# A change to a kernel

A Trainium2 kernel in Tile for eight cores. Each change is traced through the code before it is run; then its result is given, and at the end why.

## The inputs

From the reference program:

~~~python
D_MODEL = 2048
BATCH = 1
SEQ = 256
DEPTH = 1
MEM_LEN = 256
EPS = 1e-6
GLA_HEADS = 4
GLA_DK = D_MODEL // (4 * GLA_HEADS)
GLA_DV = D_MODEL // (2 * GLA_HEADS)
GLA_GATE_RANK = 16
GLA_TAU = 16.0
GLA_CHUNK = 64
SG_GROUPS = 4
SG_DIM = D_MODEL // (2 * SG_GROUPS)
SG_CHUNK = 128
XA_HEADS = 4
XA_DIM = D_MODEL // (2 * XA_HEADS)
BRANCH_W = D_MODEL // 2
N_BRANCH = 3
D_FF = 256 * ((8 * D_MODEL // 3 + 255) // 256)
IN_SPLITS = (GLA_HEADS * GLA_DK,
             GLA_HEADS * GLA_DK,
             GLA_HEADS * GLA_DV,
             GLA_HEADS * GLA_DV,
             GLA_GATE_RANK,
             SG_GROUPS * SG_DIM,
             SG_GROUPS * SG_DIM,
             XA_HEADS * XA_DIM,
             N_BRANCH * D_MODEL)
IN_WIDTH = 12304
kernel_name = "hybrid_gla_gmlp_memxattn_macaron"
_first_inputs = setup_float32
_narrow_inputs = setup_float32
~~~

The reference program's inputs, by name, type and shape, before any split over the cores:

~~~text
x: bfloat16 [1, 256, 2048]
mem: bfloat16 [1, 256, 2048]
ffn1_norm: bfloat16 [1, 2048]
ffn1_w_gate: bfloat16 [1, 2048, 5632]
ffn1_w_up: bfloat16 [1, 2048, 5632]
ffn1_w_down: bfloat16 [1, 5632, 2048]
mix_norm: bfloat16 [1, 2048]
mem_norm: bfloat16 [1, 2048]
w_in: bfloat16 [1, 2048, 12304]
gla_w_gate_up: bfloat16 [1, 16, 512]
gla_gate_bias: bfloat16 [1, 512]
gla_out_norm: bfloat16 [1, 4, 256]
sg_ln_g: bfloat16 [1, 4, 256]
sg_ln_b: bfloat16 [1, 4, 256]
sg_w_s: bfloat16 [1, 4, 128, 128]
sg_b_s: bfloat16 [1, 4, 128]
w_kv_mem: bfloat16 [1, 2048, 2048]
w_branch: bfloat16 [1, 3, 1024, 2048]
w_out: bfloat16 [1, 2048, 2048]
ffn2_norm: bfloat16 [1, 2048]
ffn2_w_gate: bfloat16 [1, 2048, 5632]
ffn2_w_up: bfloat16 [1, 2048, 5632]
ffn2_w_down: bfloat16 [1, 5632, 2048]
final_norm: bfloat16 [2048]
~~~

## The kernel

This version passes the check below. Parts that the changes do not touch are left out, as marked.

~~~python
import numpy as np
import concourse.bass as bass
from concourse import mybir
ALL = ("core_a", "core_b", "hbm")
HEAD = ("core_a", "core_b")
def input_shard_spec():
    return {
        "ffn1_w_gate": (None, None, ALL),
        "ffn1_w_up": (None, None, ALL),
        "ffn1_w_down": (None, ALL, None),
        "ffn2_w_gate": (None, None, ALL),
        "ffn2_w_up": (None, None, ALL),
        "ffn2_w_down": (None, ALL, None),
        "mix_norm": (None, ALL),
        "ffn2_norm": (None, ALL),
        "w_branch": (None, None, None, ALL),
        "w_out": (None, None, ALL),
        "gla_w_gate_up": (None, None, HEAD),
        "gla_gate_bias": (None, HEAD),
        "gla_out_norm": (None, HEAD, "hbm"),
        "sg_ln_g": (None, HEAD, None),
        "sg_ln_b": (None, HEAD, None),
# ... lines 23 to 25 left out
BF = mybir.dt.bfloat16
F32 = mybir.dt.float32
OP = mybir.AluOpType
AF = mybir.ActivationFunctionType
AX = mybir.AxisListType
G8 = [list(range(8))]
EPS = 1e-6
I32 = mybir.dt.int32
KO = [0, 2, 4, 6, 8, 10, 12, 14, 1, 3, 5, 7, 9, 11, 13, 15]
def kernel(tc, ins, outs):
    nc = tc.nc
    V, S, T, P, Y = nc.vector, nc.scalar, nc.tensor, nc.gpsimd, nc.sync
    out = outs[0][0]
    pid = nc.partition_id()
    head = pid // 2
    half = pid % 2
    with (
        tc.sbuf_pool(name="cst", bufs=1) as cst,
        tc.sbuf_pool(name="wts", bufs=1) as wts,
        tc.sbuf_pool(name="act", bufs=1) as act,
        tc.sbuf_pool(name="tmp", bufs=2) as tmp,
        tc.psum_pool(name="ps", bufs=6) as ps,
        tc.psum_pool(name="pt", bufs=2) as pt,
    ):
        nstream = [0]
        def acc():
            return ps.tile([128, 512], F32, name="acc", tag="acc")
        def tp(shape, dt):
            return pt.tile(shape, dt, name="tp", tag="tp")
        def xchg(kind, dst, src, pat, **kw):
            nstream[0] += 1
            with tc.collective(replica_groups=G8, shared_outs=[dst], sems=1, stream=f"x{nstream[0]}") as cc:
                (r,) = cc.sems
                inc = cc.remote_dma_broadcast_einops(dst, src, remote_sem=r, **{kind: pat}, **kw)
                cc.wait_inc(r, inc, acquire=[dst])
        chain = []
        L = {}
        held = {}
        depth = [8]
        def after(d, other):
            tc.add_manual_dep(d.ins, other.ins.name, mybir.DependencyInfo(mybir.DependencyClass.Sync, mybir.DependencyReason.DATA), reason="pace")
        def load(dst, src):
            d = Y.dma_start(out=dst, in_=src)
            if len(chain) >= depth[0]:
                after(d, chain[-depth[0]])
            chain.append(d)
            return d
        def small(dst, src):
            return P.dma_start(out=dst, in_=src)
# ... lines 75 to 85 left out
        ident = cst.tile([128, 128], BF, name="ident")
        load(ident[:], ident_d[:])
        xsb = act.tile([128, 2, 2048], BF, name="xs", tag="s4")
        xs = [xsb[:, i, :] for i in range(2)]
        def load_x(j):
            for i in range(2):
                load(xs[i][:, 1024 * j:1024 * j + 1024], ins["x"][0, 128 * i:128 * i + 128, 1024 * j:1024 * j + 1024])
        load_x(0)
        vr1 = cst.tile([16, 128], BF, name="vr1")
        S.dma_start(out=vr1[:], in_=ins["ffn1_norm"][0].rearrange("(r c) -> r c", c=128))
        identf = cst.tile([128, 128], F32, name="identf")
        V.tensor_copy(identf[:], ident[:])
        vr = cst.tile([48, 128], BF, name="vr")
        V.memset(vr[:], 0.0)
        small(vr[16:32, :], ins["mem_norm"][0].rearrange("(r c) -> r c", c=128))
        small(vr[32:34, :], ins["mix_norm"][0].rearrange("(r c) -> r c", c=128))
        small(vr[34:36, :], ins["ffn2_norm"][0].rearrange("(r c) -> r c", c=128))
        small(vr[36:37, :], ins["gla_gate_bias"][0].rearrange("(r c) -> r c", c=128))
        small(vr[37:38, :], ins["gla_out_norm"][0])
        small(vr[38:39, :], ins["sg_b_s"][0])
        pack = cst.tile([128, 256], F32, name="pack")
        mask = pack[:, 0:128]
        blk = pack[:, 128:256]
        ones = cst.tile([128, 128], BF, name="ones")
        V.memset(ones[:], 1.0)
        onesf = cst.tile([128, 128], F32, name="onesf")
        V.memset(onesf[:], 1.0)
        scan1 = cst.tile([128, 256], F32, name="scan1")
        V.memset(scan1[:], 1.0)
        pwm = acc()
        for _ in range(6):
            T.matmul(pwm[:], ones[:], scan1[:].bitcast(BF), start=True, stop=True)
        vec = cst.tile([128, 48], F32, name="vec")
        vecb = cst.tile([128, 48], BF, name="vecb")
        def wtile(shape, name, off):
            return wts.tile(shape, BF, name=name, offset=off)
        def load_gu(n, groups, step, also=lambda k0: None):
            sg = ins[f"ffn{n}_w_gate"][0].rearrange("(k p) f -> p k f", p=128)
            su = ins[f"ffn{n}_w_up"][0].rearrange("(k p) f -> p k f", p=128)
            ks, k0 = [], 0
            for g in groups:
                w = wtile([128, g, 1408], f"wgu{n}_{k0}", 2816 * k0)
                a = KO[k0] if step == 2 else k0
                sl = slice(a, a + step * (g - 1) + 1, step)
                d = load(w[:, :, 0:704], sg[:, sl, :])
                L[f"gu{n}_{k0}b"] = load(w[:, :, 704:1408], su[:, sl, :])
                L[f"gu{n}_{k0}"] = d
                ks += [w[:, j, :] for j in range(g)]
                k0 += g
                also(k0)
            return ks
        def load_d(n):
            src = ins[f"ffn{n}_w_down"][0]
            wd = []
            for j in range(5):
                w = wtile([128, 2048], f"wd{n}_{j}", 45056 + 4096 * j)
                load(w[:], src[128 * j:128 * j + 128, :])
                wd.append(w)
            w0 = wtile([128, 1024], f"wd{n}_5", 45056 + 4096 * 5)
            for u in range(2):
                (Y.dma_start if u == 0 else load)(w0[64 * u:64 * u + 64, :], src[640:704, 1024 * u:1024 * u + 1024])
            return wd, w0
        def rstd_of(dst, *parts):
            n = dst.shape[-1]
            vh = tmp.tile([128, 4], F32, name="nvh")[:, 0:n]
            yi = tmp.tile([128, 4], I32, name="nyi")[:, 0:n]
            y = tmp.tile([128, 4], F32, name="ny")[:, 0:n]
            w = tmp.tile([128, 4], F32, name="nw")[:, 0:n]
# ... lines 154 to 169 left out
        def diag(rc):
            dg = tmp.tile([128, 256], F32, name="dg", tag="sg")
            for i in range(2):
                V.tensor_scalar(dg[:, 128 * i:128 * i + 128], identf[:], rc[:, i:i + 1], None, op0=OP.mult)
            return dg
        def gain_T(src, dst, gcol, i, j, parts):
            def tr(p, c, n):
                for m in range(n):
                    a = 8 * j + c + m
                    T.transpose(p[:, m, :], src[i][:, 128 * a:128 * a + 128], ident[:])
# ... lines 180 to 182 left out
            for c, n, e, big in parts:
                if big == "share":
                    p = whole[:, c:c + n, :]
                else:
                    t = ps.tile([128, n, 128], BF, name="acc", tag="acc") if big else tp([128, n, 128], BF)
# ... lines 188 to 193 left out
                else:
                    for m in range(n):
                        S.activation(o[:, m, :], p[:, m, :], AF.Copy, scale=vec[:, gcol + a + m:gcol + a + m + 1])
        def tok_ss(src, name):
            ss = act.tile([128, 2], F32, name=f"ss_{name}")
            junk = act.tile([128, 2048], BF, name="junk", tag="mga0")
            for i in range(2):
                S.activation(junk[:], src[i][:], AF.Square, accum_out=ss[:, i:i + 1])
            return ss
        def tok_rstd(ss, name):
            rc = act.tile([128, 2], F32, name=f"rc_{name}")
            rstd_of(rc[:], (ss[:], 1.0 / 2048, EPS))
            return rc, diag(rc)
        def tok_bc(dg, name, tag="rbx"):
            p = tp([128, 256], F32)
            T.matmul(p[:], onesf[:], dg[:], start=True, stop=True)
            rb = act.tile([128, 256], F32, name=f"rb_{name}", tag=tag)
            S.copy(rb[:], p[:])
            return rb
        def ffn(wg, wd, wd0, ks, rhs, rb, rc2, hook, lead=0):
            banks = [acc() for _ in range(6)]
            def dst(m):
                return banks[m // 2][:, 256 * (m % 2):256 * (m % 2) + 256]
            def mm(i, m, t=None):
                o = 640 if m == 10 else 128 * (m // 2) + 768 * (m % 2)
                d, b = (dst(m), rhs(ks[i])) if t is None else (dst(m)[:, 128 * t:128 * t + 128], rhs(ks[i], t))
                T.matmul(d, wg[i][:, o:o + 128], b, start=(i == 0 and m % 2 == 0 and t != 1), stop=(i == 15 and (m % 2 == 1 or m == 10)), skip_group_check=True)
# ... lines 221 to 243 left out
            hT = act.tile([128, 5, 256], BF, name="hT", tag="hT")
            h0 = act.tile([128, 256], BF, name="h0", tag="h0")
            sg0 = act.tile([64, 256], F32, name="sg0", tag="sg0")
            rbv = None
            for m in (5, 0, 1, 2, 3, 4):
# ... lines 249 to 254 left out
                sg = sg0 if m == 5 else tmp.tile([128, 256], F32, name="sg", tag="sg")
                V.tensor_tensor(sg[0:pr, :], banks[m][0:pr, 0:256], rbv[0:pr, :], op=OP.mult)
                S.activation(sg[0:pr, :], sg[0:pr, :], AF.Silu)
                if m == 5:
                    continue
                lo = banks[m - 1][64:128, 256:512] if m else banks[5][64:128, 0:256]
                V.tensor_tensor(hT[0:64, m, :], sg[0:64, :], lo, op=OP.mult)
                V.tensor_tensor(hT[64:128, m, :], sg[64:128, :], banks[m][0:64, 256:512], op=OP.mult)
            for u in range(2):
                V.tensor_tensor(h0[64 * u:64 * u + 64, :], sg0[:], banks[4][64:128, 256:512], op=OP.mult)
            hook("h", 0)
            for hf in range(2):
                part = act.tile([128, 2048], BF, name=f"part{hf}", tag=f"part{hf}")
                tl = slice(128 * hf, 128 * hf + 128)
                cols = [(512 * n, 512) for n in range(4)]
                if hf and lead:
                    cols[3:] = [(1536, 256), (1792, 256)]
                N = len(cols)
                pd = [acc() for _ in range(N)]
                five = [(n, 5) for n in (0, 2, 1, 3, 4)[0:N]]
                if hf:
# ... lines 276 to 282 left out
                for x, (n, k) in enumerate(seq):
                    lo, w = cols[n]
                    if k == 5:
                        u = lo // 1024
                        T.matmul(pd[n][:, 0:w], h0[64 * u:64 * u + 64, tl], wd0[64 * u:64 * u + 64, lo - 1024 * u:lo - 1024 * u + w], start=(first[n] == 5), stop=(end[n] == 5))
                    else:
                        T.matmul(pd[n][:, 0:w], hT[:, k, tl], wd[k][:, lo:lo + w], start=(first[n] == k), stop=(end[n] == k))
                    if k == end[n]:
                        o = part[:, lo:lo + w]
                        sc = rc2[:, hf:hf + 1]
                        if n % 2:
                            last = S.activation(o, pd[n][:, 0:w], AF.Copy, scale=sc)
                        else:
                            last = V.tensor_scalar(o, pd[n][:, 0:w], sc, None, op0=OP.mult)
                        held["part"] = part
                        hook(f"d{hf}", n)
                    hook(f"s{hf}", x)
                yield part, last
        with tc.manual_schedule(engines={mybir.EngineType.PE, mybir.EngineType.SP, mybir.EngineType.DVE, mybir.EngineType.Activation}):
            ms = [act.tile([128, 2048], BF, name=f"ms{i}", tag=f"ms{i}") for i in range(2)]
            pair = cst.tile([8, 128], F32, name="pair")
            def also(k0):
                if k0 == 6:
                    load_x(1)
                if k0 == 8:
                    load(pack[:], pack_d[:])
                    Y.dma_start(out=pair[:], in_=pair_d[bass.ds(head, 1), :, :].rearrange("a r p -> (a r) p"))
            wg1 = load_gu(1, [1, 1, 2, 2, 2, 2, 2, 2, 2], 1, also)
            depth[0] = 3
            wd1, wd01 = load_d(1)
            for i in range(2):
                load(ms[i][:], ins["mem"][0, 128 * i:128 * i + 128, :])
            xo = act.tile([128, 2, 256], BF, name="xo")
            Y.dma_start(out=xo[:], in_=ins["x"][0].rearrange("(i p) f -> p i f", p=128)[:, :, bass.ds(pid * 256, 256)])
            gu = cst.tile([16, 128], BF, name="gu")
            small(gu[:], ins["gla_w_gate_up"][0])
            lng1 = cst.tile([1, 2, 256], BF, name="lng1")
            small(lng1[:, 0, :], ins["sg_ln_g"][0])
            small(lng1[:, 1, :], ins["sg_ln_b"][0])
            ws = cst.tile([128, 128], BF, name="ws")
            small(ws[:], ins["sg_w_s"][0, 0])
            fg8 = cst.tile([8, 256], BF, name="fg8")
            small(fg8[:], ins["final_norm"].rearrange("(b f) -> b f", b=8))
            sel8 = cst.tile([8, 128], F32, name="sel8")
            small(sel8[:], sel8_d[:])
            win = ins["w_in"][0].rearrange("(k p) f -> p k f", p=128)
            wkv_s = ins["w_kv_mem"][0].rearrange("(k p) f -> p k f", p=128)
            wkv = wtile([128, 16, 384], "wkv", 15872)
            for j in range(2):
                load(wkv[:, 8 * j:8 * j + 8, 0:256], wkv_s[:, 8 * j:8 * j + 8, bass.ds(head * 256, 256)])
            for j in range(2):
                load(wkv[:, 8 * j:8 * j + 8, 256:384], wkv_s[:, 8 * j:8 * j + 8, bass.ds(pid * 128 + 1024, 128)])
            wk = wtile([128, 16, 128], "wk", 0)
            wv = wtile([128, 16, 144], "wv", 8192)
            wr = wtile([128, 16, 128], "wr", 28160)
            def load_h(dst, off, name):
                for j in range(2):
                    d = load(dst[:, 8 * j:8 * j + 8, :], win[:, 8 * j:8 * j + 8, bass.ds(off, 128)])
                    L[f"{name}{j}"] = d
            load_h(wv[:, :, 0:128], pid * 128 + 1024, "wv")
            load(wv[:, :, 128:144], win[:, :, 3072:3088])
            load_h(wk, head * 128 + half * 512, "wk")
            wxq = wtile([128, 16, 256], "wxq", 33792)
            for j in range(2):
                d = load(wxq[:, 8 * j:8 * j + 8, :], win[:, 8 * j:8 * j + 8, bass.ds(head * 256 + 5136, 256)])
                L[f"wxq{j}"] = d
            load_h(wr, pid * 128 + 2048, "wr")
            wsg = wtile([128, 16, 512], "wsg", 69632)
            for j in range(2):
                L[f"wsg{j}"] = load(wsg[:, 8 * j:8 * j + 8, 0:256], win[:, 8 * j:8 * j + 8, bass.ds(head * 256 + 3088, 256)])
                load(wsg[:, 8 * j:8 * j + 8, 256:512], win[:, 8 * j:8 * j + 8, bass.ds(head * 256 + 4112, 256)])
            wga = wtile([128, 16, 768], "wga", 45056)
            for i in (2, 1, 0):
                for j in range(2):
                    L[f"wga{i}{j}"] = load(wga[:, 8 * j:8 * j + 8, 256 * i:256 * i + 256], win[:, 8 * j:8 * j + 8, bass.ds(pid * 256 + (6160 + 2048 * i), 256)])
            wb = wtile([128, 24, 256], "wb", 16896)
            wbs = ins["w_branch"][0].rearrange("b (k p) f -> p b k f", p=128)
            for i in (2, 0, 1):
                L[f"wb{i}"] = load(wb[:, 8 * i:8 * i + 8, :], wbs[:, i])
            wo = wtile([128, 16, 256], "wo", 33792)
            wos = ins["w_out"][0].rearrange("(k p) f -> p k f", p=128)
            for j in range(2):
                L[f"wo{j}"] = load(wo[:, 8 * j:8 * j + 8, :], wos[:, 8 * j:8 * j + 8, :])
            wg2 = load_gu(2, [2] * 8, 1)
            wd2, wd02 = load_d(2)
            xT = act.tile([128, 16, 256], BF, name="xT", tag="s8c")
            pv = tp([128, 16], BF)
            T.transpose(pv[:], vr1[:], ident[0:16, 0:16])
            V.tensor_copy(vecb[:, 0:16], pv[:])
            V.tensor_copy(vec[:, 0:16], pv[:])
            for c, e, big in ((0, "V", False), (4, "S", True)):
                for i in range(2):
                    gain_T(xs, xT, 0, i, 0, [(c, 4, e, big)])
            ssx = act.tile([128, 2, 2], F32, name="ssx")
            rcxh = act.tile([128, 2], F32, name="rcxh")
            def x_ss(j):
                junk = act.tile([128, 2048], BF, name="junk", tag="mga0")
                for i in range(2):
                    S.activation(junk[:, 0:1024], xs[i][:, 1024 * j:1024 * j + 1024], AF.Square, accum_out=ssx[:, j, i:i + 1])
            def x_rest(i):
                if i == 0:
                    x_ss(1)
                gain_T(xs, xT, 0, i, 1, [(0, 5, "V", False), (5, 3, "S", False)])
            def x_norm():
                ss = act.tile([128, 2], F32, name="ss_x")
                V.tensor_tensor(ss[:], ssx[:, 0, :], ssx[:, 1, :], op=OP.add)
                rcx, held["dgx"] = tok_rstd(ss, "x")
                V.tensor_scalar(rcxh[:], rcx[:], 0.5, None, op0=OP.mult)
            x_ss(0)
            wsT = cst.tile([128, 128], BF, name="wsT")
            bsh = cst.tile([128, 1], F32, name="bsh")
            ngb = cst.tile([128, 1], F32, name="ngb")
            lngb = cst.tile([128, 2, 256], F32, name="lngb")
            fgb = cst.tile([128, 256], F32, name="fgb")
            def setup(n):
                if n == 0:
                    pv = tp([128, 48], BF)
                    T.transpose(pv[:], vr[:], ident[0:48, 0:48])
                    V.tensor_copy(vec[:, 16:48], pv[:, 16:48])
                    V.tensor_copy(vecb[:, 16:48], pv[:, 16:48])
                if n == 1:
                    pw = tp([128, 128], BF)
                    T.transpose(pw[:], ws[:], ident[:])
                    V.scalar_tensor_tensor(wsT[:], pw[:], 0.5, mask, op0=OP.mult, op1=OP.mult)
                    V.tensor_scalar(bsh[:], vec[:, 38:39], 0.5, None, op0=OP.mult)
                    V.tensor_scalar(ngb[:], vec[:, 36:37], -1.0, None, op0=OP.mult)
                if n == 2:
                    pl = tp([128, 512], F32)
                    T.matmul(pl[:], ones[0:1, :], lng1[:].rearrange("a b c -> a (b c)"), start=True, stop=True)
                    S.copy(lngb[:].rearrange("p a b -> p (a b)"), pl[:])
            def setup_final():
                sel8b = cst.tile([8, 128], BF, name="sel8b")
                V.tensor_copy(sel8b[:], sel8[:])
                pf = tp([128, 256], F32)
                T.matmul(pf[:], sel8b[:], fg8[:], start=True, stop=True)
                S.copy(fgb[:], pf[:])
            def hook1(w, i):
                if w == "k" and 5 <= i <= 6:
# ... lines 421 to 425 left out
                if (w, i) == ("h", 0):
                    held["m"] = tok_ss(ms, "m")
                if (w, i) == ("s1", 22):
                    held["m"] = tok_rstd(held["m"], "m")
                if (w, i) == ("s0", 23):
                    held["mT"] = act.tile([128, 16, 256], BF, name="mT", tag="s8c")
                at = (("s0", 23), ("s1", 4), ("s1", 9), ("s1", 18))
                if (w, i) in at:
                    j = at.index((w, i))
                    gain_T(ms, held["mT"], 16, j // 2, j % 2, [(0, 5, "V", "share"), (5, 3, "S", "share")])
            rsb = []
            for hf, (part, last) in enumerate(ffn(wg1, wd1, wd01, list(range(16)), lambda k: xT[:, k, :], lambda: tok_bc(held["dgx"], "x"), rcxh, hook1)):
                rb_ = act.tile([128, 8, 256], BF, name=f"rs{hf}", tag=f"rs{hf}")
                xchg("rearrange", rb_[:], part[:].rearrange("p (s f) -> p s f", s=8), "R P S F -> S P R F")
                rsb.append(rb_)
            after(L["wk0"], last)
            mT = held["mT"]
            rcm, dgm = held["m"]
            px1 = [acc() for _ in range(2)]
            def fold(hf, c):
                d = px1[c][:, 128 * hf:128 * hf + 128]
                T.matmul(d, xo[:, hf, 128 * c:128 * c + 128], ident[:], start=True, stop=False)
                for r in range(8):
                    T.matmul(d, rsb[hf][:, r, 128 * c:128 * c + 128], ident[:], start=False, stop=(r == 7))
            def gather_x():
                return act.tile([128, 2, 8, 256], BF, name="ag_x", tag="s4")
            def send_x(g, n, hg):
                xchg("repeat", g[:, n], hg[:], "R p f -> S p R f")
            def sumsq(parts, name):
                p = tp([128, 256], F32)
                for lo, n, tiles in parts:
                    for c in range(2):
                        T.matmul(p[:, lo:lo + n], ones[:], tiles[c], start=(c == 0), stop=(c == 1))
                row = act.tile([1, 256], F32, name=f"row_{name}", tag="row")
                held["row"] = S.copy(row[:], p[0:1, :])
                rows = act.tile([8, 256], F32, name=f"rows_{name}", tag="rows")
                xchg("repeat", rows[:], row[:], "R p f -> S (R p) f")
                return rows
            def rstd_cols(rows, name):
                pc = tp([128, 2], F32)
                for i in range(2):
                    T.matmul(pc[:, i:i + 1], rows[:, 128 * i:128 * i + 128], onesf[0:8, 0:1], start=True, stop=True)
                rc = act.tile([128, 2], F32, name=f"rc_{name}")
                rstd_of(rc[:], (pc[:], 1.0 / 2048, EPS))
                return rc, diag(rc)
            fold(0, 0)
            fold(0, 1)
            kTm = act.tile([128, 2, 256], BF, name="kTm")
            kTl = act.tile([128, 2, 256], BF, name="kTl")
            pks = []
            def mem_k(c):
                pk = acc()[:, 0:256]
                for k in range(16):
                    T.matmul(pk, wkv[:, k, 128 * c:128 * c + 128], mT[:, k, :], start=(k == 0), stop=(k == 15))
                pks.append(pk)
            mem_k(0)
            rbm = tok_bc(dgm, "m", "rb_o")
            x1 = act.tile([128, 2, 256], F32, name="x1")
            x1g = act.tile([128, 2, 256], F32, name="x1g")
            xgb = gather_x()
            xg = [xgb[:, c] for c in range(2)]
            sqs = []
            for c in range(2):
                fold(1, c)
                hg = act.tile([128, 256], BF, name=f"hg{c}", tag=f"hg{c}")
                held["hg"] = V.tensor_scalar(hg[:], px1[c][:, 0:256], vec[:, 32 + c:33 + c], None, op0=OP.mult)
                send_x(xgb, c, hg)
                sq = tmp.tile([128, 256], BF, name="sq", tag="sqb")
                S.activation(sq[:], px1[c][:, 0:256], AF.Square)
                sqs.append(sq[:])
                S.copy(x1[:, c, :], px1[c][:, 0:256])
                V.tensor_scalar(x1g[:, c, :], x1[:, c, :], vec[:, 34 + c:35 + c], None, op0=OP.mult)
            mem_k(1)
            rows1 = sumsq([(0, 256, sqs)], "x1")
            after(L["wk1"], held["row"])
            for c in range(2):
                kf = tmp.tile([128, 256], F32, name="kf", tag="sg")
                V.tensor_tensor(kf[:], pks[c], rbm[:], op=OP.mult)
                V.tensor_copy(kTm[:, c, :], kf[:])
                V.tensor_tensor(kTl[:, c, :], kf[:], kTm[:, c, :], op=OP.subtract)
            vms = act.tile([128, 2, 128], BF, name="vms")
            for i in range(2):
                pvm = acc()[:, 0:128]
                for k in range(16):
                    T.matmul(pvm, mT[:, k, 128 * i:128 * i + 128], wkv[:, k, 256:384], start=(k == 0), stop=(k == 15))
                S.activation(vms[:, i, :], pvm, AF.Copy, scale=rcm[:, i:i + 1])
            vma = act.tile([128, 8, 256], BF, name="vma", tag="mga1")
            xchg("repeat", vma[:], vms[:].rearrange("p m c -> p (m c)"), "R p f -> S p R f")
            def hx(k):
                return xg[k % 2][:, k // 2, :]
            pvg = acc()
            for i in range(2):
                for n, k in enumerate(KO):
                    if i == 1 and n == 6:
                        rc1, dg1 = rstd_cols(rows1, "x1")
                    T.matmul(pvg[:, 256 * i:256 * i + 144], hx(k)[:, 128 * i:128 * i + 128], wv[:, k, :], start=(n == 0), stop=(n == 15))
            vg = act.tile([128, 2, 144], BF, name="vg")
            for i in range(2):
                V.tensor_scalar(vg[:, i, :], pvg[:, 256 * i:256 * i + 144], rc1[:, i:i + 1], None, op0=OP.mult)
            Kx = act.tile([128, 4, 2, 128], BF, name="Kx")
            V.memset(Kx[:], 0.0)
            hown = act.tile([128, 16, 128], BF, name="hown", tag="hT")
            for c in range(2):
                S.copy(hown[:, c:16:2, :], xg[c][:, :, bass.ds(half * 128, 128)])
            def proj(d, w):
                for n, k in enumerate(range(16)):
                    T.matmul(d, w[:, k, :], hx(k), start=(n == 0), stop=(n == 15))
            pqk = acc()
            proj(pqk[:, 0:256], wk)
            pg = tp([16, 256], BF)
            for i in range(2):
                T.transpose(pg[:, 128 * i:128 * i + 128], vg[:, i, 128:144], ident[:])
            glT = act.tile([16, 256], BF, name="glT")
            S.copy(glT[:], pg[:])
            rb1 = tok_bc(dg1, "x1", "rb_x1")
            vm = act.tile([128, 2, 256], BF, name="vm")
            for m in range(2):
                S.copy(vm[:, m, :].rearrange("p (s c) -> p s c", s=2), vma[:, bass.ds(head * 2, 2), 128 * m:128 * m + 128])
            qkb = act.tile([128, 256], BF, name="qkb")
            d = V.tensor_tensor(qkb[:], pqk[:, 0:256], rb1[:], op=OP.mult)
            after(L["wsg1"], d)
            qka = act.tile([128, 8, 256], BF, name="qka", tag="mga0")
            xchg("repeat", qka[:], qkb[:], "R p f -> S p R f")
            qk = act.tile([128, 2, 256], BF, name="qk")
            V.tensor_copy(qk[:], qka[:, bass.ds(head * 2, 2), :])
            qT, kT = qk[:, 0, :], qk[:, 1, :]
            rch = act.tile([128, 1], F32, name="rch")
            V.tensor_copy(rch[:], rc1[:, bass.ds(half, 1)])
            rcs = act.tile([128, 1], F32, name="rcs")
            V.tensor_scalar(rcs[:], rch[:], float(0.5 ** 0.5), None, op0=OP.mult)
            pxq = acc()
            def xq_mm(c):
                for n, k in enumerate(range(16)):
                    T.matmul(pxq[:, 128 * c:128 * c + 128], wxq[:, k, 128 * c:128 * c + 128], hown[:, k, :], start=(n == 0), stop=(n == 15))
            xq_mm(0)
            pz = tp([128, 256], F32)
            T.matmul(pz[:], gu[:], glT[:], start=True, stop=True)
            xq_mm(1)
            W1 = act.tile([128, 1024], F32, name="W1", tag="ms0")
            W2 = act.tile([128, 1024], F32, name="W2", tag="ms1")
            zm = W2[:, 768:1024]
            S.activation(zm, pz[:], AF.Softplus, bias=ngb[:], scale=-1.0)
            B = act.tile([128, 257], F32, name="B")
            V.memset(B[:, 0:1], 0.0)
            V.tensor_tensor_scan(B[:, 1:257], scan1[:], zm, 0.0, op0=OP.mult, op1=OP.add)
            nb = act.tile([128, 9], F32, name="nb")
            V.tensor_scalar(nb[:, 0:8], B[:, 16:241:32], -1.0 / 16, None, op0=OP.mult)
            V.tensor_scalar(nb[:, 8:9], B[:, 128:129], -1.0 / 16, None, op0=OP.mult)
            b128 = act.tile([128, 1], F32, name="b128")
            V.tensor_scalar(b128[:], B[:, 128:129], 1.0 / 16, None, op0=OP.mult)
            rbh = act.tile([128, 128], F32, name="rbh")
            S.copy(rbh[:], rb1[:, bass.ds(half * 128, 128)])
            xq = act.tile([128, 2, 128], BF, name="xq")
            xql = act.tile([128, 2, 128], BF, name="xql")
            xqf = tmp.tile([128, 2, 128], F32, name="xqf", tag="sg")
            for c in range(2):
                V.scalar_tensor_tensor(xqf[:, c, :], pxq[:, 128 * c:128 * c + 128], 1.0 / 16, rbh[:], op0=OP.mult, op1=OP.mult)
            V.tensor_copy(xq[:], xqf[:])
            V.tensor_tensor(xql[:], xqf[:], xq[:], op=OP.subtract)
            CL = float(np.exp(60.0))
            D = W1[:, 0:1024].rearrange("p (h d) -> p h d", h=2)
            offs = [0, 32, 96, 192]
            Dq = W2[:, 0:256]
            V.tensor_tensor(Dq.rearrange("p (b t) -> p b t", b=8), B[:, 1:257].rearrange("p (b t) -> p b t", b=8), B[:, 16:241:32].unsqueeze(2).to_broadcast([128, 8, 32]), op=OP.subtract)
            for i in range(4):
                n = 32 * (i + 1)
                for h in range(2):
                    S.activation(D[:, h, offs[i]:offs[i] + n], B[:, 1 + 128 * h:1 + 128 * h + n], AF.Exp, scale=1.0 / 16, bias=nb[:, 4 * h + i:4 * h + i + 1])
            S.activation(Dq, Dq, AF.Exp, scale=-1.0 / 16)
            S.activation(D[:, 0, 320:448], B[:, 1:129], AF.Exp, scale=1.0 / 16, bias=nb[:, 8:9])
            S.activation(D[:, 1, 320:448], B[:, 129:257], AF.Exp, scale=-1.0 / 16, bias=b128[:])
            kTv = kT.rearrange("p (h t) -> p h t", h=2)
            for i in range(4):
                n = 32 * (i + 1)
                V.scalar_tensor_tensor(Kx[:, i, :, 0:n], D[:, :, offs[i]:offs[i] + n], CL, kTv[:, :, 0:n], op0=OP.min, op1=OP.mult)
            ga = act.tile([128, 3, 512], BF, name="ga")
            def gate_stream():
                for i, c in ((2, 0), (1, 0), (2, 1), (1, 1), (0, 0), (0, 1)):
                        p = acc()
                        for n, k in enumerate(range(16)):
                            T.matmul(p[:, 0:256], wga[:, k, 256 * i + 128 * c:256 * i + 128 * c + 128], hx(k), start=(n == 0), stop=(n == 15))
                            if n == 15:
                                pend.append((p, i, c))
                            yield
            pend = []
            gates = gate_stream()
            def gate_out():
                while pend:
                    p, i, c = pend.pop(0)
                    gs2 = tmp.tile([128, 256], F32, name="gs2", tag="sg")
                    V.tensor_tensor(gs2[:], p[:, 0:256], rb1[:], op=OP.mult)
                    S.activation(ga[:, i, 256 * c:256 * c + 256], gs2[:], AF.Sigmoid)
            def fill(n, out=True):
                for _ in range(n):
                    next(gates, None)
                    if out:
                        gate_out()
            pr = acc()
            proj(pr[:, 0:256], wr)
            psg = acc()
            def sg_mm(lo, hi):
                for n, k in enumerate(range(16)):
                    if lo <= n < hi:
                        T.matmul(psg[:], hown[:, k, :], wsg[:, k, :], start=(n == 0), stop=(n == 15))
            sg_mm(0, 8)
            pss = tp([128, 256], F32)
            for n, (a, b) in enumerate(((xq, kTm), (xq, kTl), (xql, kTm))):
                for c in range(2):
                    T.matmul(pss[:], a[:, c, :], b[:, c, :], start=(n == 0 and c == 0), stop=(n == 2 and c == 1))
            nm = tmp.tile([128, 1], F32, name="nm")
            V.tensor_reduce(nm[:], pss[:], axis=AX.X, op=OP.max, negate=True)
            pe = act.tile([128, 256], F32, name="pe")
            sm = tmp.tile([128, 1], F32, name="sm")
            S.activation(pe[:], pss[:], AF.Exp, bias=nm[:], accum_out=sm[:])
            qx = act.tile([128, 256], BF, name="qx")
            held["qx"] = V.scalar_tensor_tensor(qx[:], Dq, CL, qT, op0=OP.min, op1=OP.mult)
            kd = act.tile([128, 128], BF, name="kd")
            V.tensor_tensor(kd[:], kT[:, 0:128], D[:, 0, 320:448], op=OP.mult)
            qe = act.tile([128, 128], BF, name="qe")
            held["qe"] = V.tensor_tensor(qe[:], qT[:, 128:256], D[:, 1, 320:448], op=OP.mult)
            rr = act.tile([128, 256], F32, name="rr")
            V.tensor_tensor(rr[:], pr[:, 0:256], rb1[:], op=OP.mult)
            sg_mm(8, 12)
            pkd = tp([128, 128], BF)
            T.transpose(pkd[:], kd[:], ident[:])
            kdt = act.tile([128, 128], BF, name="kdt")
            V.tensor_copy(kdt[:], pkd[:])
            pst = acc()[:, 0:256].rearrange("p (h t) -> p h t", h=2)
            for hf in range(2):
                for i in range(4):
                    T.matmul(pst[:, hf, 32 * i:32 * i + 32], Kx[:, i, hf, :], qx[:, 128 * hf + 32 * i:128 * hf + 32 * i + 32], start=True, stop=True)
            rsm = tmp.tile([128, 1], F32, name="rsm")
            V.reciprocal(rsm[:], sm[:])
            pb = act.tile([128, 256], BF, name="pb")
            V.tensor_scalar(pb[:], pe[:], rsm[:], None, op0=OP.mult)
            sT = act.tile([128, 2, 128], BF, name="sT")
# ... lines 662 to 666 left out
            Sb = act.tile([128, 128], BF, name="Sb")
            S.activation(Sb[:], pS[:], AF.Copy, scale=128.0 ** -0.5)
            ppt = tp([128, 2, 128], BF)
            for m in range(2):
                T.transpose(ppt[:, m, :], pb[:, 128 * m:128 * m + 128], ident[:])
            pT = act.tile([128, 2, 128], BF, name="pT")
            V.tensor_copy(pT[:], ppt[:])
            se = act.tile([128, 512], F32, name="se", tag="se2k")
            S.activation(se[:], psg[:], AF.Erf, scale=rcs[:])
            po = acc()
            fill(10)
            T.matmul(po[:, 0:128], vg[:, 0, 0:128], sT[:, 0, :], start=True, stop=True)
            T.matmul(po[:, 128:256], vg[:, 1, 0:128], sT[:, 1, :], start=True, stop=False)
            T.matmul(po[:, 128:256], Sb[:], qe[:], start=False, stop=True)
            osq = act.tile([128, 256], BF, name="osq")
            S.activation(osq[:], po[:, 0:256], AF.Square)
            pox = tp([128, 2, 128], F32)
            for c in range(2):
                for m in range(2):
                    T.matmul(pox[:, c, :], vm[:, m, 128 * c:128 * c + 128], pT[:, m, :], start=(m == 0), stop=(m == 1))
            sx = act.tile([128, 512], F32, name="sx", tag="sx2k")
            S.activation(sx[:], psg[:], AF.Copy, scale=rch[:])
            fill(6)
            pos = tp([128, 256], F32)
            T.matmul(pos[:], ones[:], osq[:], start=True, stop=True)
            orow = act.tile([1, 256], F32, name="orow")
            d = V.tensor_copy(orow[:], pos[0:1, :])
            after(L["wga01"], d)
            held["orow"] = d
            orows = act.tile([8, 256], F32, name="orows")
            xchg("repeat", orows[:], orow[:], "R p f -> S (R p) f")
            yx = act.tile([128, 256], BF, name="yx")
            d = S.copy(yx[:], pox[:].rearrange("p c t -> p (c t)"))
            after(d, held["orow"])
            yxa = act.tile([128, 8, 256], BF, name="yxa", tag="rs1")
            xchg("repeat", yxa[:], yx[:], "R p f -> S p R f")
            rsg = act.tile([128, 256], F32, name="rsg")
            S.activation(rsg[:], rr[:], AF.Sigmoid)
            V.scalar_tensor_tensor(se[:, 256:512], se[:, 256:512], 1.0, sx[:, 256:512], op0=OP.add, op1=OP.mult)
            st6 = tmp.tile([128, 6], F32, name="st6")
            V.bn_stats(st6[:], se[:, 256:512])
            mv = tmp.tile([128, 2], F32, name="mv")
# ... lines 709 to 711 left out
            vn = act.tile([128, 256], F32, name="vn")
            vnb = act.tile([128, 256], BF, name="vnb")
# ... lines 714 to 718 left out
            rcv = tmp.tile([128, 3], F32, name="rcv")
# ... lines 720 to 725 left out
            yg = act.tile([128, 256], BF, name="yg")
            V.tensor_tensor(yg[:], rsg[:], ors[:], op=OP.mult)
            yga = act.tile([128, 8, 256], BF, name="yga")
# ... lines 729 to 733 left out
            ysg = act.tile([128, 256], BF, name="ysg")
# ... lines 735 to 739 left out
            ysT = act.tile([128, 256], BF, name="ysT")
            d = S.copy(ysT[:], pys[:].rearrange("p c t -> p (c t)"))
            after(L["wb1"], d)
            ysa = act.tile([128, 8, 256], BF, name="ysa", tag="rs0")
            xchg("repeat", ysa[:], ysT[:], "R p f -> S p R f")
            fill(17)
            mg = act.tile([128, 2, 256], F32, name="mg", tag="se2k")
            mga = []
            def branch(i, h, c, p):
                for k in range(8):
                    if i == 0:
                        rhs = yga[:, k, 128 * h:128 * h + 128]
                    else:
                        rhs = (ysa, yxa)[i - 1][:, 2 * (k // 2) + h, 128 * (k % 2):128 * (k % 2) + 128]
                    T.matmul(p[:, 128 * c:128 * c + 128], wb[:, 8 * i + k, 128 * c:128 * c + 128], rhs, start=(k == 0), stop=(k == 7))
            def halves(t, h):
                return t.rearrange("p (c t) -> p c t", c=2)[:, :, 128 * h:128 * h + 128]
            for h in range(2):
                gz = tmp.tile([128, 512], F32, name="gz", tag="t2k")
                mgb = act.tile([128, 256], BF, name=f"mgb{h}")
# ... lines 760 to 773 left out
                m_ = act.tile([128, 8, 256], BF, name=f"mga{h}", tag=f"mga{h}")
                xchg("repeat", m_[:], mgb[:], "R p f -> S p R f")
                mga.append(m_)
            x2b = act.tile([128, 2, 256], BF, name="x2b")
# ... lines 778 to 780 left out
            x2 = act.tile([128, 2, 256], F32, name="x2", tag="sx2k")
            for h in range(2):
                hl = slice(128 * h, 128 * h + 128)
                hg = act.tile([128, 256], BF, name=f"hgx{h}", tag=f"hg{h}")
# ... lines 785 to 792 left out
                sq = tmp.tile([128, 256], BF, name="sq", tag="sqb")
# ... lines 794 to 796 left out
            rc2h = act.tile([128, 2], F32, name="rc2h")
            x2t = []
            def rhs2(k, t=None):
                f = slice(128 * (k % 2), 128 * (k % 2) + 128)
                return xg2[:, :, k // 2, f] if t is None else xg2[:, t, k // 2, f]
            epst = cst.tile([128, 1], F32, name="epst")
            V.memset(epst[:], EPS)
            rfs = []
            sel = act.tile([128, 1152], BF, name="sel", tag="ms0")
            def send_part(hf, b0, b1):
                if b0 == 0:
                    rfs.append(act.tile([128, 2048], BF, name=f"rf{hf}", tag=f"rs{hf}"))
                xchg("rearrange", rfs[hf][:, 256 * b0:256 * b1], held["part"][:, 256 * b0:256 * b1], "R (S t) f -> S (R t) f", sizes={"t": 16})
            def hook2(w, i):
                if (w, i) == ("h", 0):
                    warm = tmp.tile([128, 1], F32, name="sd")
# ... lines 813 to 817 left out
                if w == "k" and i in (1, 2):
# ... lines 819 to 822 left out
                    xt = act.tile([128, 256], BF, name=f"xt{hf}")
                    V.tensor_copy(xt[:], p[:])
                    xr = act.tile([128, 256], BF, name=f"xr{hf}")
# ... lines 826 to 840 left out
            fss = [tmp.tile([128, 1], F32, name="fss") for _ in range(2)]
            def fold_y(hf, lo, hi):
                if lo == 0:
                    T.matmul(pf[hf], ident[:], x2t[hf][:], start=True, stop=False)
                for b in range(lo, hi):
                    T.matmul(pf[hf], sel[:, 128 * b:128 * b + 128], rfs[hf][:, 256 * b:256 * b + 256], start=False, stop=(b == 7))
                if hi == 8:
                    fsq = tmp.tile([128, 256], F32, name="fsq", tag="sg")
                    S.activation(fsq[:], pf[hf], AF.Square, accum_out=fss[hf][:])
            def norm_y(hf):
                pq = tp([128, 1], F32)
                T.matmul(pq[:], blk, fss[hf][:], start=True, stop=True)
                sd = tmp.tile([128, 1], F32, name="sd")
                S.activation(sd[:], pq[:], AF.Sqrt, scale=1.0 / 2048, bias=epst[:])
                fr = tmp.tile([128, 1], F32, name="fr")
                V.reciprocal(fr[:], sd[:])
                y = tmp.tile([128, 256], BF, name="y")
                held["y"] = V.scalar_tensor_tensor(y[:], pf[hf], fr[:], fgb[:], op0=OP.mult, op1=OP.mult)
                ya = act.tile([128, 8, 256], BF, name=f"yf{hf}", tag=f"part{hf}")
                xchg("repeat", ya[:], y[:], "R (b t) f -> S (t b) R f", sizes={"b": 8, "t": 16})
                yas.append(ya)
# ... lines 862 to 871 left out
~~~

## The check

Each version is built for the chip and then run in the instruction-level simulator with its race detector on. The run must end, and the outputs must be finite and agree with the reference within bounds. A version can fail by a data race, a semaphore race, a deadlock, NaN or inf, wrong values, a read of memory that it has not written, or a refusal by the build. The simulator fills memory that was never written with NaN and refuses most reads of bytes that still belong to an earlier tile. Tile gives a tile its slot at its first write; tiles of one tag take their slots in the order in which the code first writes them, while other ready work may be reordered; a deadlock over slots is found when the kernel is built. The race detector takes semaphore waits and drains, with what follows from them, as order. Queue order serves between TensorE's matmuls and transposes, except in the row-tile case below; on another engine it does not order a compute instruction's write after an earlier compute instruction's read, whatever the distance. It also counts as data races, when nothing orders them, two engines on one PSUM bank and 32-partition quadrant, reads included; two matmuls from different row tiles of one tiling mode into one bank and quadrant; and two Pool instructions in which different Q7 cores both read or both write the same 16 partitions, the cores being counted from each operand's start partition. A wait on an engine's compute instruction covers its earlier compute instructions. Most reads of SBUF or PSUM bytes last written under another tensor's name are refused, padding included.

## Change 1, to the kernel above

~~~diff
--- before.py
+++ after.py
@@ -11,6 +11,7 @@
         "ffn2_w_gate": (None, None, ALL),
         "ffn2_w_up": (None, None, ALL),
         "ffn2_w_down": (None, ALL, None),
+        "w_kv_mem": (None, None, ALL),
         "mix_norm": (None, ALL),
         "ffn2_norm": (None, ALL),
         "w_branch": (None, None, None, ALL),
@@ -327,11 +328,9 @@
             small(sel8[:], sel8_d[:])
             win = ins["w_in"][0].rearrange("(k p) f -> p k f", p=128)
             wkv_s = ins["w_kv_mem"][0].rearrange("(k p) f -> p k f", p=128)
-            wkv = wtile([128, 16, 384], "wkv", 15872)
+            wkv = wtile([128, 16, 256], "wkv", 15872)
             for j in range(2):
-                load(wkv[:, 8 * j:8 * j + 8, 0:256], wkv_s[:, 8 * j:8 * j + 8, bass.ds(head * 256, 256)])
-            for j in range(2):
-                load(wkv[:, 8 * j:8 * j + 8, 256:384], wkv_s[:, 8 * j:8 * j + 8, bass.ds(pid * 128 + 1024, 128)])
+                load(wkv[:, 8 * j:8 * j + 8, :], wkv_s[:, 8 * j:8 * j + 8, :])
             wk = wtile([128, 16, 128], "wk", 0)
             wv = wtile([128, 16, 144], "wv", 8192)
             wr = wtile([128, 16, 128], "wr", 28160)
@@ -438,9 +437,9 @@
                 rb_ = act.tile([128, 8, 256], BF, name=f"rs{hf}", tag=f"rs{hf}")
                 xchg("rearrange", rb_[:], part[:].rearrange("p (s f) -> p s f", s=8), "R P S F -> S P R F")
                 rsb.append(rb_)
-            after(L["wk0"], last)
+            after(L["wxq0"], last)
             mT = held["mT"]
-            rcm, dgm = held["m"]
+            dgm = held["m"][1]
             px1 = [acc() for _ in range(2)]
             def fold(hf, c):
                 d = px1[c][:, 128 * hf:128 * hf + 128]
@@ -470,16 +469,11 @@
                 return rc, diag(rc)
             fold(0, 0)
             fold(0, 1)
-            kTm = act.tile([128, 2, 256], BF, name="kTm")
-            kTl = act.tile([128, 2, 256], BF, name="kTl")
-            pks = []
-            def mem_k(c):
-                pk = acc()[:, 0:256]
-                for k in range(16):
-                    T.matmul(pk, wkv[:, k, 128 * c:128 * c + 128], mT[:, k, :], start=(k == 0), stop=(k == 15))
-                pks.append(pk)
-            mem_k(0)
-            rbm = tok_bc(dgm, "m", "rb_o")
+            pks = [acc()[:, 0:256] for _ in range(2)]
+            def mem_k(c, lo, hi):
+                for k in range(lo, hi):
+                    T.matmul(pks[c], wkv[:, k, 128 * c:128 * c + 128], mT[:, k, :], start=(k == 0), stop=(k == 15))
+            mem_k(0, 0, 8)
             x1 = act.tile([128, 2, 256], F32, name="x1")
             x1g = act.tile([128, 2, 256], F32, name="x1g")
             xgb = gather_x()
@@ -495,22 +489,24 @@
                 sqs.append(sq[:])
                 S.copy(x1[:, c, :], px1[c][:, 0:256])
                 V.tensor_scalar(x1g[:, c, :], x1[:, c, :], vec[:, 34 + c:35 + c], None, op0=OP.mult)
-            mem_k(1)
+            rbm = tok_bc(dgm, "m", "rb_o")
+            mem_k(0, 8, 16)
+            khl = act.tile([128, 2, 512], BF, name="khl", tag="mga1")
+            def mem_out(c):
+                kf = tmp.tile([128, 256], F32, name="kf", tag="sg")
+                cl = slice(256 * c, 256 * c + 256)
+                V.tensor_tensor(kf[:], pks[c], rbm[:], op=OP.mult)
+                V.tensor_copy(khl[:, 0, cl], kf[:])
+                held["lo"] = V.tensor_tensor(khl[:, 1, cl], kf[:], khl[:, 0, cl], op=OP.subtract)
+            mem_out(0)
             rows1 = sumsq([(0, 256, sqs)], "x1")
-            after(L["wk1"], held["row"])
-            for c in range(2):
-                kf = tmp.tile([128, 256], F32, name="kf", tag="sg")
-                V.tensor_tensor(kf[:], pks[c], rbm[:], op=OP.mult)
-                V.tensor_copy(kTm[:, c, :], kf[:])
-                V.tensor_tensor(kTl[:, c, :], kf[:], kTm[:, c, :], op=OP.subtract)
-            vms = act.tile([128, 2, 128], BF, name="vms")
-            for i in range(2):
-                pvm = acc()[:, 0:128]
-                for k in range(16):
-                    T.matmul(pvm, mT[:, k, 128 * i:128 * i + 128], wkv[:, k, 256:384], start=(k == 0), stop=(k == 15))
-                S.activation(vms[:, i, :], pvm, AF.Copy, scale=rcm[:, i:i + 1])
-            vma = act.tile([128, 8, 256], BF, name="vma", tag="mga1")
-            xchg("repeat", vma[:], vms[:].rearrange("p m c -> p (m c)"), "R p f -> S p R f")
+            mem_k(1, 0, 16)
+            mem_out(1)
+            after(L["wr0"], held["lo"])
+            kva = []
+            for n in range(2):
+                kva.append(wtile([128, 8, 512], f"kva{n}", 45056 + 8192 * n))
+                xchg("repeat", kva[n][:], khl[:, n, :], "R p f -> S p R f")
             def hx(k):
                 return xg[k % 2][:, k // 2, :]
             pvg = acc()
@@ -538,9 +534,11 @@
             glT = act.tile([16, 256], BF, name="glT")
             S.copy(glT[:], pg[:])
             rb1 = tok_bc(dg1, "x1", "rb_x1")
-            vm = act.tile([128, 2, 256], BF, name="vm")
-            for m in range(2):
-                S.copy(vm[:, m, :].rearrange("p (s c) -> p s c", s=2), vma[:, bass.ds(head * 2, 2), 128 * m:128 * m + 128])
+            kv = act.tile([128, 2, 512], BF, name="kv")
+            S.copy(kv[:], kva[0][:].rearrange("p (g h) f -> p g h f", g=2)[:, :, bass.ds(head, 1), :].rearrange("p g h f -> p g (h f)"))
+            kTl = act.tile([128, 2, 256], BF, name="kTl")
+            S.copy(kTl[:].rearrange("p c m -> p (c m)"), kva[1][:, bass.ds(head, 1), :].rearrange("p h f -> p (h f)"))
+            kTm = kv[:, 0, :].rearrange("p (c m) -> p c m", c=2)
             qkb = act.tile([128, 256], BF, name="qkb")
             d = V.tensor_tensor(qkb[:], pqk[:, 0:256], rb1[:], op=OP.mult)
             after(L["wsg1"], d)
@@ -561,6 +559,12 @@
             pz = tp([128, 256], F32)
             T.matmul(pz[:], gu[:], glT[:], start=True, stop=True)
             xq_mm(1)
+            pvt = ps.tile([128, 2, 256], BF, name="acc", tag="acc")
+            for m in range(2):
+                for c in range(2):
+                    T.transpose(pvt[:, m, 128 * c:128 * c + 128], kv[:, 1, 256 * c + 128 * m:256 * c + 128 * m + 128], ident[:])
+            vm = act.tile([128, 2, 256], BF, name="vm")
+            S.copy(vm[:], pvt[:])
             W1 = act.tile([128, 1024], F32, name="W1", tag="ms0")
             W2 = act.tile([128, 1024], F32, name="W2", tag="ms1")
             zm = W2[:, 768:1024]
~~~

### Trace

1. Hunks in order.
 - Spec: `"w_kv_mem": (None, None, ALL)`, so each core holds one eighth of the last axis.
 - `wkv` shrinks from 384 to 256 columns at offset 15872, loaded whole.
 - The edge on `wk0` moves to `wxq0`; `rcm` is dropped.
 - `kTm`, old `kTl` and whole `mem_k` go; `pks` are two `acc` tiles and `mem_k` takes a range.
 - `rbm` moves later. New are `khl` (tag `mga1`), `mem_out` and an edge lo → `wr0`. `vms`, `vma` and the row → `wk1` edge go. `kva0`/`kva1` are at wts offsets 45056 and 53248, with two exchanges.
 - `kv` and `kTl` are copied on ScalarE by `head`; `kTm` becomes a view.
 - Four PE transposes go into `pvt` (tag `acc`), then `vm`.

2. Do the shard's columns match the heads? `w_out` is also sharded by ALL and pairs with `xo` at `pid * 256`, so rank r holds columns 256r to 256r+255. The old loads put K of head h at `head * 256` and V at 1024 onward. Rank h therefore owns K of head h, and rank 4+h owns V of head h, since the old V pieces `pid * 128 + 1024` for pids 2h and 2h+1 make 1024+256h. The view `"p (g h) f -> p g h f"` with g=2 at `head` picks ranks head and 4+head. For pid 5, head 2, these are ranks 2 and 6. The mapping holds.

3. Are the layouts inside f right? `mem_out(c)` writes `khl[:, 0, 256c:256c+256]` from `pks[c]`, which is features 128c.. by 256 tokens. So f = 256c + token, and `kTm` as `"p (c m) -> p c m"` gives the old `[feature, c, token]`. `kTl` comes from `kva[1]` at rank head, the low part of K. The score matmuls index `b[:, c, :]` on both, as shaped.

4. V used to be scaled by `rcm` per token partition. Here tokens lie on the free axis, and `rbm` is the same statistic broadcast over partitions, so the scaling is equivalent. The rounded high half of V is used, bf16 as before. The transpose of `kv[:, 1, 256c+128m : +128]` lands tokens of block m on partitions at `pvt[:, m, 128c:...]`, so `vm[:, m, 128c+d]` is feature 128c+d. For m=1, c=1, columns 384 to 511 go to `pvt[:, 1, 128:256]`. This equals the old `(s c)` order.

5. Operand legality. `pvt` is bf16, as is `kv`. The PSUM page says bf16 transposes write in pairs as aligned words; every run here is 128 elements with unit step and starts on a 4-byte boundary, so each element lands in place. They overwrite, so sharing one bank costs nothing. ScalarE reads bf16 from PSUM legally. `pvt` takes 1024 bytes of a bank.

6. PSUM groups. `mem_k(0, 0, 8)` opens a group in `pks[0]`, then fold matmuls run in the `px1` banks, then `mem_k(0, 8, 16)` closes it. The two `acc` tiles are distinct banks, so the fold's start flag cannot clear `pks[0]`'s bits. `mem_out(0)` on VectorE reads `pks[0]` while TensorE fills `pks[1]`, another bank.

7. Can the six `acc` slots lock? First writes run `px1[0]`, `px1[1]`, `pks[0]`, `pks[1]`, `pvg`, `pqk`, `pxq`, `pvt`, `pr`, `psg`. `pxq` and `pvt` follow the two `px1`, whose readers (`hg`, `sq`, `x1`) come earlier on their queues. `pr` and `psg` follow `pks`, freed by `mem_out`. `pst` follows `pvg`, freed by the `vg` multiplies. No slot waits on a later PE instruction.

8. The diagonal `dgm` lives in tmp tag `sg` with two buffers. Does the later `tok_bc` read a recycled slot? Between its making at `("s1", 22)` and the matmul, the printed lines allocate no other `sg` after the fold starts (`sq` has tag `sqb`); the first `kf` comes after the broadcast. Closed; any use in the unseen hook lines would be tracked by releases.

9. wts ranges. `wkv` is 15872 to 24064; `wr` at 28160 and `wv` (8192 to 12800) are clear of it. `kva0` is 45056 to 53248, `kva1` 53248 to 61440. Those bytes belong first to `wd1_0..3` (45056 to 61440), then to `wga` (45056 to 69632).

10. Here is the main suspicion: the `wga` loads stand earlier in the code than the `kva` exchanges. If `wga` took the bytes first, `kva` would wait for the gate matmuls. Those follow the transposes of `kv` on TensorE, and `kv` needs `kva`: a cycle. What keeps `wga` back? SP runs in written order: `wr0`, `wr1`, the `wsg` loads, `wga2`. `after(L["wr0"], held["lo"])` holds `wr0` until the last `khl` write. `after(L["wsg1"], d)` holds `wsg1`, and so every `wga` load, until `qkb`.

11. Does `qkb` follow the exchanges' start? `qkb` needs `pqk` (after 32 `pvg` matmuls and 16 `wk` matmuls), `rb1`, and through it `rows1` arriving from all cores. The `kva` exchanges need only `khl`, complete at `held["lo"]`, which precedes `vg` and `qkb` on VectorE, and the `wd1` bytes, free since the feed-forward ended. So the `kva` writes become ready well ahead of the `wga` writes, and slots go by first write. `kva1` is the tighter one if it follows `kva0`'s wait. No printed edge puts its first write before `qkb`; readiness order makes it the likely result, not a strict one.

12. Does anything circular remain once `kva` holds the bytes? `wga` then waits for the two ScalarE copies into `kv` and `kTl`. Before them ScalarE needs `hown`, `glT` and `rb1`, built from `wv`, `wk` and the x exchange. `wv` and `wk` precede `wr0` on SP; `wxq` precedes `wr` too and waits for `last`. No load that `kv` depends on sits behind `wga`.

13. Remote safety. Peers write into `kva`, whose offset is the same everywhere, and `shared_outs=[dst]` names it to the collective, as for the other exchange buffers. `wait_inc(..., acquire=[dst])` covers the copies' reads. Each exchange has its own stream. All eight blocks are written before a read.

14. `khl` in `mga1` is 2048 bytes against 4096 for `mga1`'s later tile, which waits for its release. All of `khl` is written before sending. The act pool grows about 512 bytes (`kv` 2048, less `kTm` 1024 and `vms` 512); its total cannot be formed. The two moved or removed edges were pacing for `wk`; `wk` and `wv` overlie the gate/up tiles and still follow their release.

15. Weighing: layout, scaling and banks close. The riskiest new access is the `kva` writes over bytes shared with `wga`; `after(L["wsg1"], d)` together with SP order holds `wga` back. The remaining fault would be a build-time deadlock if `wga` were placed first. A pass is forecast.

Verdict before the run: it passes the check (chance of passing: 70 in 100).

### Result

The version deadlocked.

~~~text
concourse.bass_interp.DeadlockException: Deadlock detected!
Tile ag_x_1515 (needed by I-1602, InstRemoteDMABroadcastHostgenTriggerAnt from kernel.py::58) is waiting for a slot of tag 's4' of pool 'act' (bufs=1); all of that tag's slots are held by ag_x_798.
If the tiles on a line above must be live at the same time, raise bufs= for their tag or give some of them another tag.
Core 0, ins I-243, InstDMACopy from kernel.py::69 deadlocked waiting for instruction I-1204, InstTensorCopy from kernel.py::697 to complete in instruction I-243
Core 0, ins I-245, InstDMACopy from kernel.py::69 deadlocked waiting for instruction I-243, InstDMACopy from kernel.py::69 to start in instruction I-245
Core 0, ins I-246, InstDMACopy from kernel.py::69 deadlocked waiting for instruction I-245, InstDMACopy from kernel.py::69 to start in instruction I-246
Core 0, ins I-247, InstDMACopy from kernel.py::69 deadlocked waiting for instruction I-1322, InstTensorCopy from kernel.py::745 to complete in instruction I-247
Core 0, ins I-250, InstDMACopy from kernel.py::69 deadlocked waiting for instruction I-249, InstDMACopy from kernels/tile
~~~

## Trying a fix

Steps 10 and 11 weigh the right cycle but let readiness decide it. Tiles placed by offset that overlap keep their first writes in program order, and the `wga` loads (45056 to 69632) and `load_d(2)` are written before the `kva` exchanges (45056 to 61440). So `kva0` and `kva1` wait for the gate matmuls. TensorE reaches those only after the transposes of `kv`, which need `kva`. I-243 (`wga01`) waits for `orow`, line 697. I-247 (`wb1`) waits for `ysT`, line 745. `ag_x_1515` waits for `ag_x_798`, which the gates read. The message is cut. The offsets chosen for `kva` set this off. The repair must put both exchanges before `wga` and `wd2` in program order. The loads between them move along, since a gate load behind `wb1` on SP would close another cycle.

~~~diff
--- before.py
+++ after.py
@@ -351,18 +351,4 @@
                 L[f"wsg{j}"] = load(wsg[:, 8 * j:8 * j + 8, 0:256], win[:, 8 * j:8 * j + 8, bass.ds(head * 256 + 3088, 256)])
                 load(wsg[:, 8 * j:8 * j + 8, 256:512], win[:, 8 * j:8 * j + 8, bass.ds(head * 256 + 4112, 256)])
-            wga = wtile([128, 16, 768], "wga", 45056)
-            for i in (2, 1, 0):
-                for j in range(2):
-                    L[f"wga{i}{j}"] = load(wga[:, 8 * j:8 * j + 8, 256 * i:256 * i + 256], win[:, 8 * j:8 * j + 8, bass.ds(pid * 256 + (6160 + 2048 * i), 256)])
-            wb = wtile([128, 24, 256], "wb", 16896)
-            wbs = ins["w_branch"][0].rearrange("b (k p) f -> p b k f", p=128)
-            for i in (2, 0, 1):
-                L[f"wb{i}"] = load(wb[:, 8 * i:8 * i + 8, :], wbs[:, i])
-            wo = wtile([128, 16, 256], "wo", 33792)
-            wos = ins["w_out"][0].rearrange("(k p) f -> p k f", p=128)
-            for j in range(2):
-                L[f"wo{j}"] = load(wo[:, 8 * j:8 * j + 8, :], wos[:, 8 * j:8 * j + 8, :])
-            wg2 = load_gu(2, [2] * 8, 1)
-            wd2, wd02 = load_d(2)
             xT = act.tile([128, 16, 256], BF, name="xT", tag="s8c")
             pv = tp([128, 16], BF)
@@ -508,4 +494,18 @@
                 kva.append(wtile([128, 8, 512], f"kva{n}", 45056 + 8192 * n))
                 xchg("repeat", kva[n][:], khl[:, n, :], "R p f -> S p R f")
+            wga = wtile([128, 16, 768], "wga", 45056)
+            for i in (2, 1, 0):
+                for j in range(2):
+                    L[f"wga{i}{j}"] = load(wga[:, 8 * j:8 * j + 8, 256 * i:256 * i + 256], win[:, 8 * j:8 * j + 8, bass.ds(pid * 256 + (6160 + 2048 * i), 256)])
+            wb = wtile([128, 24, 256], "wb", 16896)
+            wbs = ins["w_branch"][0].rearrange("b (k p) f -> p b k f", p=128)
+            for i in (2, 0, 1):
+                L[f"wb{i}"] = load(wb[:, 8 * i:8 * i + 8, :], wbs[:, i])
+            wo = wtile([128, 16, 256], "wo", 33792)
+            wos = ins["w_out"][0].rearrange("(k p) f -> p k f", p=128)
+            for j in range(2):
+                L[f"wo{j}"] = load(wo[:, 8 * j:8 * j + 8, :], wos[:, 8 * j:8 * j + 8, :])
+            wg2 = load_gu(2, [2] * 8, 1)
+            wd2, wd02 = load_d(2)
             def hx(k):
                 return xg[k % 2][:, k // 2, :]
~~~

`kva` now waits only for `wd1`, whose matmuls are done, and `wga` waits for the ScalarE copies into `kv` and `kTl`. Those need `wv`, `wk` and the exchanges, none behind `wga` on SP. The loads keep their order and edges, no printed use of their names falls before the new place, and no space is added. The risks are a left-out use of a moved name and a second fault in the new V path. A pass is likely. Chance of passing: 82 in 100.

The patched version passed the check.

The pass confirms that writing both exchanges before the overlapping loads removes the deadlock; the patched version was not run on a chip. It cures the fault for the check and keeps the sharded memory projection. It gives up any overlap of the `wga` loads with the exchanges and the copies into `kv` and `kTl`. No run tested moving fewer loads, so the cycle behind `wb1` is argued, not proven. The try said that the repair must move the exchanges ahead of `wga` and `wd2`; that holds only while `kva` keeps its offsets, and no run tried other bytes for it. The printed part of the message does not name `kva`; the pass of a patch that only moves the later loads below the exchanges ties the deadlock to it.

## Why change 1 failed

Of tiles placed by offset that overlap, Tile keeps the first writes in program order, and each waits for the last use of the tiles written earlier on its bytes. The readiness of a write or an edge such as `after(L["wsg1"], d)` does not change that order. Before the change these lines were safe because `vma` lay in `act` under tag `mga1`, off the bytes of `wga`.

On a chip. The build stops while the instructions are being ordered, so no program exists and nothing reaches a chip.

The trace in hindsight. Step 11 went wrong. Step 10 had written out the cycle, but step 11 set it aside with "readiness order makes it the likely result". The edge on `wsg1` delays when the `wga` loads run; it does not put their first write later in the code.

Step 9's byte ranges recount correctly, but its list of owners left out `wd2_0` to `wd2_3`, which share 45056 to 61440 and were also loaded above the exchanges. It did not place `kva` in that list. Step 12 then argued only from the case in which `kva` already holds the bytes. Step 15 repeated the error by saying that the edge "holds `wga` back", although it did name a build-time deadlock as the remaining risk.

The patched version keeps the change's column mapping, `pvt` layout and `acc` rotation and passes, so steps 2 to 7 were sound where the result turned on them.

To carry over. When a new tile is placed at a fixed offset over bytes that a later-phase tile also uses, compare the code positions of their first writes. If the later-phase tile is written first and its readers come after a use of the new tile, a pacing edge on its loads does not break the cycle.
